# A change to a kernel

A Trainium2 kernel in raw Bass. Each change is traced through the code before it is run; then its result is given, and at the end why.

## The inputs

From the reference program:

~~~python
D_MODEL = 1024
BATCH = 1
SEQ = 256
DEPTH = 2
NORM_EPS = 1e-6
CONV_K = 4
ATTN_HEADS = 8
ATTN_HEAD_DIM = 64
ATTN_WIDTH = ATTN_HEADS * ATTN_HEAD_DIM
DILATED_PATTERNS = ((128, 1), (512, 4), (2048, 16))
ATTN_BLOCK = 128
LRU_WIDTH = D_MODEL // 2
LRU_BLOCKS = 8
LRU_C = 8.0
AB_IN = 3 * ATTN_WIDTH + 2 * LRU_WIDTH
DN_HEADS = 8
DN_HEAD_DIM = 128
DN_WIDTH = DN_HEADS * DN_HEAD_DIM
DN_CHUNK = 64
DN_IN = 4 * DN_WIDTH + 2 * DN_HEADS
XA_HEADS = 4
XA_HEAD_DIM = D_MODEL // XA_HEADS
N_MEM = 256
D_FF = ((8 * D_MODEL // 3 + 127) // 128) * 128
DEPTH_2 = 4
N_MIXERS = 3
CHUNK = 64
RET_HEADS = 4
RET_QK_DIM = D_MODEL // RET_HEADS
RET_V_DIM = 2 * D_MODEL // RET_HEADS
RET_IN = 2 * RET_HEADS * RET_QK_DIM + 2 * RET_HEADS * RET_V_DIM
ROPE_BASE = 10000.0
CONV_WIDTH = 31
GLA_HEADS = 4
GLA_K_DIM = D_MODEL // 2 // GLA_HEADS
GLA_V_DIM = D_MODEL // GLA_HEADS
GLA_IN = 2 * GLA_HEADS * GLA_K_DIM + 2 * GLA_HEADS * GLA_V_DIM
GLA_GATE_RANK = 16
D_FF_2 = 4 * D_MODEL
def setup_inputs(seed=0):
    out = dict(first_inputs(seed))
    for name, value in second_inputs(seed + 1).items():
        if name != "x":
            out[name + "_2"] = value
    return out
def setup_inputs(seed=0):
    import zlib
    import numpy as np
    out = dict(_drawn_inputs(seed))
    spreads = {}
    factors = {'xa_norm': 7.453,
     'xa_mem_norm': 4.996,
     'lru_b_a': 8.0,
     'lru_b_x': 8.0,
     'conv_ln_bias_2': 2.795,
     'ffn2_norm': 3.114,
     'dn_o_norm': 3.157}
    for name, (base, spread) in spreads.items():
        noise = np.random.default_rng([zlib.crc32(name.encode()), seed]).standard_normal(out[name].shape)
        drawn = base * np.exp(spread * noise) if base else spread * noise
        out[name] = jnp.asarray(drawn.astype(out[name].dtype))
    for name, factor in factors.items():
        out[name] = (out[name] * factor).astype(out[name].dtype)
    return out
~~~

## The kernel

This version passes the check below. Parts that the changes do not touch are left out, as marked.

~~~python
from contextlib import ExitStack
import numpy as np
import concourse.bass as bass
from concourse import mybir
NORM_EPS = 1e-6
OUTER = 3
def layout_columns():
    sizes = [("ffn1", 16), ("mix", 16), ("xa", 16), ("xam", 16), ("ffn2", 16), ("fin", 8),
             ("ng", 128), ("cbin", 16), ("cdw", 256), ("cbdw", 8), ("clg", 8), ("clb", 8), ("cbo", 8),
             ("lcw", 16), ("lcb", 4), ("lba", 4), ("lbx", 4), ("lam", 4), ("dcw", 96), ("don", 1),
             ("wab", 128), ("gw1", 256), ("gn", 2), ("alog", 8), ("dtb", 8), ("rdl", 16),
             ("eps", 1), ("invf", 1), ("ident", 128), ("i32", 32)]
    at, out = 0, {}
# ... lines 14 to 17 left out
class Stage:
# ... lines 19 to 26 left out
    def done(self, j):
        return self.at(j, self.kc - 1) + self.width
    def bank(self, j, i=0):
        return (self.turn + j * self.width + i) % 4
    def used(self, j, i=0):
        return (self.turn + j * self.width + i) // 4
APART = {"f2.1.out": 8, "r0.o": 10, "m0.dn": 12, "c.o": 14, "m1.dn": 16, "g.o": 18, "m2.dn": 20, "r3.o": 22, "m3.dn": 24}
def stage_table():
# ... lines 35 to 57 left out
    for name, kc, groups, width in rows:
        outer = 2 if name in ("c.o", "g.o", "xo0", "xo1", "r0.o", "r3.o") else OUTER if name in ("f1.0.in", "r0.q", "c.in", "g.qk", "r3.q") or name.endswith(".up") else 0
# ... lines 60 to 63 left out
class Signal:
    def __init__(self, sem, keys):
        self.sem, self.value, self.given = sem, {}, 0
        for key in keys:
            self.value[key] = len(self.value) + 1
    def __getitem__(self, key):
        return self.value[key]
    def give(self, key):
        self.given += 1
        assert self.value[key] == self.given, key
        return 1
class Tally:
    def __init__(self, sem):
        self.sem, self.n = sem, 0
# ... lines 78 to 80 left out
def build_program(nc, w, pk, cp, xT_in, mem_in, pos_in, out):
# ... lines 82 to 88 left out
    ST, NBLOCKS = stage_table()
    NTILES = w.shape[0]
    assert NBLOCKS == 4 * NTILES
    NRAW, NSPL = 7, 5
    ctx = ExitStack()
    with ctx:
        def sb(name, n, dt=F32):
            return ctx.enter_context(nc.sbuf_tensor(name, [128, n], dt))
        def sem(name):
# ... lines 98 to 110 stand in the diff
        PGS = sb("PG", 24576)
        PG = [PGS[:, i * 2048:(i + 1) * 2048] for i in range(12)]
        CP = sb("CP", 1536)
        MEM, SQ, Y8 = PG[11], PG[8], PG[9]
        RST = sb("RST", 258)
        RTK = RST[:, 256:258]
        RT2 = sb("RT2", 256)
# ... lines 118 to 122 left out
        BK = [ctx.enter_context(nc.psum_tensor(f"B{i}", [128, 512], F32)) for i in range(8)]
# ... lines 124 to 126 left out
        def r3(ap, t=256):
# ... lines 128 to 132 left out
        def hc(j):
            return slice(j * 512, (j + 1) * 512)
        def cc(c):
            return slice(c * 256, (c + 1) * 256)
# ... lines 137 to 145 left out
        s_bank = [sem(f"s_bank{i}") for i in range(8)]
# ... lines 147 to 152 left out
        ones = Signal(sem("s_ones"), ["ones"])
        mem_sq, mem_n = Signal(sem("s_mem_sq"), ["mem"]), Signal(sem("s_mem_n"), ["mem"])
        sq = Signal(sem("s_sq"), [(n, j) for n in range(NN) for j in ((0, 1, 2, "3a", "3b") if n in POST else range(4))])
        acc = Signal(sem("s_acc"), list(range(NN)))
        part_a = Signal(sem("s_part_a"), POST)
        full = Signal(sem("s_full"), [(n, c) for n in (5, 17) for c in range(8)])
# ... lines 159 to 164 stand in the diff
        hid, hid_hi, hid_lo = (Signal(sem(n), hid_keys) for n in ("s_hid", "s_hid_hi", "s_hid_lo"))
        o_keys = [("ab", p) for p in range(4)] + [("x0", p) for p in range(4)] + [("dn", p) for p in range(4)]
        o_keys += [("x1", p) for p in range(4)] + [("r0", p) for p in range(8)] + [("c", p) for p in range(4)]
        o_keys += [("g", p) for p in range(4)] + [("r3", p) for p in range(8)]
        o_hi = Signal(sem("s_o_hi"), o_keys)
        o_lo = Signal(sem("s_o_lo"), [q for q in o_keys if q[0][0] != "x" and q not in (("ab", 0), ("ab", 1))])
# ... lines 171 to 174 left out
        gy = Signal(sem("s_gy"), [("dn", j) for j in range(4)] + [("r0", j) for j in range(4)]
                    + [("g", j) for j in range(4)] + [("r3", j) for j in range(4)])
        fin = Signal(sem("s_fin"), [("dn", 0), ("dn", 2)] + [("r0", j) for j in range(4)] + [("g", 0), ("g", 2)]
                     + [("r3", j) for j in range(4)])
# ... lines 179 to 205 left out
        heads = [("dn", j) for j in range(4)] + [("r0", j) for j in range(4)] + [("g", j) for j in range(4)]
        heads += [("r3", j) for j in range(4)]
        hsq, hz = Signal(sem("s_hsq"), heads), Signal(sem("s_hz"), [key for key in heads if key[0] != "g"])
        hadd = Signal(sem("s_hadd"), [(of, j) for of in ("r0", "r3") for j in range(3)])
# ... lines 210 to 220 left out
        SQUARES = BK[ST["c.in"].bank(4)][:, 0:256]
        HP3 = BIG[:, 0:8 * 288].rearrange("p (c t) -> p c t", t=288)
        def tap_weights(c):
            return (H, PG[11], PG[4], PG[5])[c // 2][:, c % 2 * 1024:c % 2 * 1024 + 1024]
        def shifted(c, n=1):
            at = c % 2 * 1136
            room = PGS[:, 4096:6368] if c // 2 == 2 else BIG[:, 2304 + c // 2 % 3 * 2272:4576 + c // 2 % 3 * 2272]
            return room[:, at:at + n * 1136]
        def tensor_program(p):
            def mm(o, left, right, first=True, final=True):
                return p.matmul(o, left, right, start=first, stop=final, skip_group_check=True)
            def small(key):
                n = len(took)
                b = 4 + n % 3
                if n >= 3:
                    p.wait_ge(s_bank[b], n // 3)
                took[key] = (b, n + 1, n // 3 + 1)
                return BK[b]
            def keep(n):
                x = len(took)
                b = 4 + x % 3
                p.wait_ge(s_bank[b], x // 3)
                for _ in range(n):
                    mm(BK[b][:, 0:256], IDN, PK[:, 0:256])
            def freed(key):
                b, _, value = took[key]
                p.wait_ge(s_bank[b], value)
            def evacuated(name, j, i=0):
                p.wait_ge(s_bank[ST[name].bank(j, i)], ST[name].used(j, i) + 1)
# ... lines 250 to 256 left out
            def multiply(st, j, k, xh, xl, lower=None):
                hi, lo, at = tile(st, j, k)
                if k == 0 and st.used(j):
                    p.wait_ge(s_bank[st.bank(j)], st.used(j))
# ... lines 261 to 282 left out
            def third(o, hi, lo, ws, xh, xl, first, last):
                mm(o, hi[:, ws], xh, first, False)
                mm(o, hi[:, ws], xl, False, False)
                return mm(o, lo[:, ws], xh, False, last)
            late = []
            def multiply_apart(st, k, hi, lo, at, xh, xl):
                if k == 0:
                    p.wait_ge(s_bank[st.bank(3, 1)], st.used(3, 1))
# ... lines 291 to 293 left out
                if k < st.kc - 4:
                    third(ob, hi, lo, wb, xh, xl, k == 0, False).then_inc(s_block, 1)
                    return
                late.append((ob, hi, lo, wb, xh, xl, False, k == st.kc - 1))
                if k == st.kc - 1:
                    a.then_inc(part_a.sem, part_a.give(APART[st.name]))
                    for args in late:
                        third(*args).then_inc(s_block, 1)
                    late.clear()
            def multiply_tok(st, j, k, xh, xl):
                hi, lo, at = tile(st, j, k)
                ws = slice(at, at + 512)
                for tb in range(2):
                    if k == 0 and st.used(j, tb):
                        p.wait_ge(s_bank[st.bank(j, tb)], st.used(j, tb))
# ... lines 309 to 323 left out
            def added(n):
                if n:
                    p.wait_ge(s_bank[7], n)
# ... lines 327 to 366 left out
            def mem_transposes(x):
# ... lines 368 to 370 left out
                tb, q = x // 2, x % 2
# ... lines 372 to 382 left out
            def attn_lru():
                Q, K = PG[2][:, 0:1024], PG[2][:, 1024:2048]
                VV = PG[3][:, 0:1024]
# ... lines 386 to 430 left out
                for half in range(2):
                    bk = small(("abo", half))
                    for ci in range(2):
                        c = 2 * half + ci
                        for par in range(2):
                            i = 4 * par + c
                            f0 = (2 * c + par) * 64
# ... lines 438 to 447 left out
            def cross(layer, n):
                K, VV, Q, SS = PG[0], PG[1], PG[2], PG[3]
                PT = PG[9][:, :].rearrange("p (m h t) -> p m h t", m=2, h=4)
# ... lines 451 to 466 left out
                def values(head):
                    bk = small(("xo", layer, head))
                    freed(("xpt", layer, head))
                    for c in range(2):
                        for mc in range(2):
                            f0 = mc * 1024 + head * 256 + c * 128
# ... lines 473 to 493 left out
            def deltanet():
# ... lines 495 to 630 left out
                for j, k in gemm("xv1a", R67, R67, 0, 2048):
# ... lines 632 to 646 left out
                for j, k in gemm("xv1b", R67, R67, 0, 2048):
# ... lines 648 to 659 left out
                for j, k in gemm("xk1a", R67, R67, 0, 2048):
                    if j == 0 and k in (0, 1):
                        head_sums(2 + k)
                through(gemm("xk1b", R67, R67, 0, 2048))
                for j, k in gemm("dn.o", R45, R45, 0, 2048):
                    if j == 0 and k % 2 == 0:
                        p.wait_ge(o_lo.sem, o_lo["dn", k // 2])
            def mlp(i):
                n = 11 + 4 * i
                through(normed(f"m{i}.up", n))
# ... lines 670 to 676 stand in the diff
                    for jb in range(2):
                        for c in range(2):
                            a0 = (2 * hd + c) * 256
                            t = mm(bk[:, cc(jb)], K[:, a0 + jb * 128:a0 + jb * 128 + 128], Q[:, a0:a0 + 256], c == 0, c == 1)
                    t.then_inc(s_small, 1)
                def head_sums(hd):
# ... lines 683 to 698 left out
                for hd in range(4):
                    for j, k in gemm(f"{r}.g{hd}", R67, R67, 0, 2048):
                        if hd and (j, k) == (1, 0):
                            head_sums(hd - 1)
                    if hd < 3:
                        scores(hd + 1)
                    if hd == 0:
                        for j in range(2):
                            evacuated(r + ".v1", j, 0)
                            evacuated(r + ".v1", j, 1)
# ... lines 709 to 720 stand in the diff
                        head_sums(3)
                    if j == 0 and k % 2 == 0:
                        p.wait_ge(o_lo.sem, o_lo[r, k // 2])
                total(n + 1)
            def conformer():
                Cv, csq = PG[1], PG[10]
# ... lines 727 to 735 left out
                def pivot():
                    freed(("ccv", 0))
                    freed(("ccv", 1))
                    p.wait_ge(s_bank[7], 14)
                    mm(BK[7][:, 0:256], ONES[:, :], Cv[:, cc(0)], True, False)
                    mm(BK[7][:, 0:256], ONES[:, :], Cv[:, cc(1)], False, True).then_inc(c_piv.sem, c_piv.give("sum"))
                def sums():
                    p.wait_ge(c_add.sem, c_add["s"])
                    p.wait_ge(c_pivot.sem, c_pivot["p"])
                    mm(BK[7][:, 0:256], ONES[:, :], SQ[:, 1024:1280], True, False)
# ... lines 746 to 748 left out
                    mm(BK[7][:, 0:256], ONES[:, :], Cv[:, cc(6)], False, False)
# ... lines 750 to 752 left out
                    mm(BK[7][:, 0:256], ONES[:, :], Cv[:, cc(7)], False, True).then_inc(c_sums.sem, c_sums.give(1))
# ... lines 754 to 763 left out
                to_x("c.o", R45, R45, o_lo, "c", 0, 2048)
                total(14)
            def gla():
                VT, PT, XL, T1 = PG[1], PG[8], PG[3], PG[2][0:33, 0:256]
                EC, KE, EE, SB, XC = PG[4], PG[5], PG[9][:, 0:1024], PG[9][:, 1024:2048], BIG[:, 6144:6656]
# ... lines 769 to 774 left out
                def running(d, hp):
                    bk = small(("gcu", d, hp))
                    p.wait_ge(g_sp.sem, g_sp[d])
                    for i in range(2):
                        for tb in range(2):
                            at = (2 * d + tb) * 512 + (2 * hp + i) * 128
                            t = mm(bk[:, i * 256 + tb * 128:i * 256 + tb * 128 + 128], XL[:, at:at + 128],
# ... lines 782 to 806 left out
                def values(hd):
# ... lines 808 to 813 left out
                    for i in range(2):
                        for s in range(2):
                            f0 = s * 1024 + hd * 256 + i * 128
# ... lines 817 to 895 left out
        def vector_program(v):
            def lo(t):
                if t < NTILES:
                    v.wait_ge(s_hi, t + 1)
                    v.tensor_tensor(WL[t % NRAW][:, :], SL[t % NRAW][:, :], WH[t % NSPL][:, :].bitcast(F32),
                                    ALU.subtract).then_inc(s_lo, 1)
            def lo_part(part, needs, gives):
                v.wait_ge(needs, 1)
                v.tensor_tensor(WL[0][:, part], SL[0][:, part], WH[0][:, part].bitcast(F32), ALU.subtract).then_inc(gives, 1)
# ... lines 905 to 953 left out
            def done(name, j):
                v.wait_ge(s_block, ST[name].done(j))
                b = ST[name].bank(j)
                return BK[b], s_bank[b]
            def evacuated(name, j):
                v.wait_ge(s_bank[ST[name].bank(j)], ST[name].used(j) + 1)
            def had(key):
                b, value, _ = took[key]
                v.wait_ge(s_small, value)
                return BK[b], s_bank[b]
            def freed(key):
                b, _, value = took[key]
                v.wait_ge(s_bank[b], value)
            def own():
                v.wait_ge(V.sem, V.n)
            def low(n, c, gain):
                v.wait_ge(h_hi.sem, h_hi[n, c])
                v.scalar_tensor_tensor(R67[:, 2048 + c * 256:2304 + c * 256], X[:, cc(c)], gain(c), R67[:, cc(c)].bitcast(F32),
                                       ALU.mult, ALU.subtract).then_inc(h_lo.sem, h_lo.give((n, c)))
            def out_group(name, j, k, n, scale, gain):
                if j >= 2 and k == (5 if ST[name].outer else 3):
                    add_squares(n, j - 1)
                for x in landed(name, j, k):
                    if name in APART and x == 3:
                        v.wait_ge(part_a.sem, part_a[n])
                        bk = ST[name].bank(3, 0)
                        v.scalar_tensor_tensor(X[:, cc(6)], BK[bk][:, 0:256], scale, X[:, cc(6)], ALU.mult, ALU.add).then_inc(s_bank[bk], 1)
                        add_part_a(n)
                        v.wait_ge(s_block, ST[name].done(3))
                        bk = ST[name].bank(3, 1)
                        v.scalar_tensor_tensor(X[:, cc(7)], BK[bk][:, 0:256], scale, X[:, cc(7)], ALU.mult, ALU.add).then_inc(s_bank[bk], 1)
                        continue
                    bk, free = done(name, x)
                    v.scalar_tensor_tensor(X[:, hc(x)], bk[:, :], scale, X[:, hc(x)], ALU.mult, ALU.add).then_inc(free, 1)
# ... lines 988 to 998 left out
            def hid_low(f, u):
                d = PG[10][:, u % 4 * 512:u % 4 * 512 + 512]
                v.wait_ge(hid_hi.sem, hid_hi[f, u])
                v.tensor_tensor(R03[:, hc(u)], d, RB[:, hc(u)].bitcast(F32), ALU.subtract).then_inc(hid_lo.sem, hid_lo.give((f, u)))
            def scaled_to(name, j, dst, off=0):
                bk, free = done(name, j)
                v.tensor_tensor(r3(dst[:, off + j * 512:off + j * 512 + 512]), r3(bk[:, :]), RB2, ALU.mult).then_inc(free, 1)
# ... lines 1006 to 1087 left out
            def attn_lru(gain):
                Q, K = PG[2], PG[2][:, 1024:2048]
# ... lines 1090 to 1223 left out
            def cross(layer, n, gain):
                Q, SS = PG[2], PG[3]
                mx, sm = RT2[:, 0:8], RT2[:, 8:16]
                name = f"xq{layer}"
                def scores(u):
                    m = mx[:, 2 * u:2 * u + 2]
                    bk, _ = had(("xs", layer, u))
# ... lines 1231 to 1268 left out
            def deltanet(gain):
# ... lines 1270 to 1336 left out
                def eliminate(j):
# ... lines 1338 to 1345 left out
                    v.tensor_tensor(T[:, w_:16, 0:w_], T[:, w_:16, 0:w_], tmp, ALU.subtract).then_inc(V.sem, V.up())
                def invert(lev, r):
                    h = r % 2
                    if r < 2:
# ... lines 1350 to 1352 left out
                        v.tensor_tensor(r3(M1[:, hc(h)], 64), r3(bk[:, :], 64), wide(LV[lev], 8, 64), ALU.mult).then_inc(free, 1)
# ... lines 1354 to 1358 left out
                    if lev == 0:
                        v.tensor_tensor(Y[:, hc(h)], Y[:, hc(h)], bk[:, :], ALU.subtract).then_inc(free, 1)
                        v.tensor_tensor(YT2[:, hc(h)], YT2[:, hc(h)], bk2[:, :], ALU.subtract).then_inc(free2, 1)
                        return
                    v.tensor_tensor(Y[0:64, hc(h)], Y[0:64, hc(h)], bk[0:64, :], ALU.subtract).then_inc(free, 1)
# ... lines 1364 to 1368 left out
                def less_state(q):
                    freed(("duu", q))
                    bk, free = had(("dws", q))
                    v.tensor_tensor(UU[:, hc(q)], UU[:, hc(q)], bk[:, :], ALU.subtract).then_inc(free, 1)
# ... lines 1373 to 1492 left out
                def rest(j):
                    part_lo("dn", j, BIG[:, hc(j)]).then_inc(o_lo.sem, o_lo.give(("dn", j)))
# ... lines 1495 to 1504 left out
            def mlp(i, gain, chunk):
                n, f = 11 + 4 * i, f"m{i}"
                name = f + ".up"
                for j, k in walk_new(name, n, chunk):
                    for x in due(name, j, k, True):
# ... lines 1510 to 1513 left out
                        v.tensor_tensor(r3(d), r3(bk[:, :]), RB2, ALU.mult).then_inc(free, 1)
# ... lines 1515 to 1529 left out
            def rotary(i, j, k):
# ... lines 1531 to 1561 left out
                def log_gamma():
                    v.wait_ge(lgam.sem, lgam[i])
                    v.scalar_tensor_tensor(LG[:, 8:16], pc("rdl", (0 if i == 0 else 1) * 8, 8), 0.0, LG[:, 0:8],
                                           ALU.min, ALU.subtract).then_inc(V.sem, V.up())
# ... lines 1566 to 1586 left out
            def retention(i, gain, chunk):
                n, r = 9 + 4 * i, f"r{i}"
                Q, K = PG[0], PG[1]
                O, GT = BIG[:, 0:4096], BIG[:, 4096:8192]
                C, S, M = PG[4][:, 0:256], PG[4][:, 256:512], PG[5]
                def rotate(src, key):
                    x = src[:, :].rearrange("p (h a t) -> p h a t", a=2, t=256)
                    x1, x2 = x[:, :, 0, :], x[:, :, 1, :]
                    tm = [r3(PG[8][:, 0:1024]), r3(PG[8][:, 1024:2048]), r3(PG[10][:, 0:1024]), r3(PG[10][:, 1024:2048])]
# ... lines 1596 to 1598 left out
                    v.tensor_tensor(x1, tm[0], tm[1], ALU.subtract).then_inc(V.sem, V.up())
                    v.tensor_tensor(x2, tm[2], tm[3], ALU.add).then_inc(rot.sem, rot.give((i, key)))
                for j, k in walk_new(r + ".q", n, chunk):
                    for x in due(r + ".q", j, k, True):
                        if x == 0:
                            v.wait_ge(s_rst, n + 1)
                        scaled_to(r + ".q", x, Q)
                for j, k in walk(r + ".k"):
                    if k == 7:
                        scaled_to(r + ".k", j, K)
                v.wait_ge(trig.sem, trig[i, "c"])
# ... lines 1610 to 1631 stand in the diff
                        v.tensor_tensor(RB[:, 4096 + x * 512:4608 + x * 512], O[:, hc(x)], R03[:, hc(x)].bitcast(F32),
                                        ALU.subtract).then_inc(o_lo.sem, o_lo.give((r, x)))
                scores(0)
# ... lines 1635 to 1640 stand in the diff
                            scaled_to(name, j, GT, hd * 1024)
                    if hd < 3:
                        scores(hd + 1)
                    gated(r, hd, O[:, hd * 1024:(hd + 1) * 1024], GT[:, hd * 1024:(hd + 1) * 1024])
                    if hd < 3:
                        s = PG[10][:, hd % 2 * 1024:hd % 2 * 1024 + 1024]
                        v.tensor_tensor(s[:, 0:512], s[:, 0:512], s[:, 512:1024], ALU.add).then_inc(V.sem, V.up())
# ... lines 1648 to 1653 left out
            def conformer(gain, chunk):
                sg, Cv, csq, pivot = PG[0], PG[1], PG[10], SQ[:, 512:768]
                SA, QA = SQ[:, 1024:1536], SQ[:, 1536:2048]
                def take(c):
                    bk, free = had(("ccv", c))
                    v.scalar_tensor_tensor(Cv[:, cc(c)], bk[:, 0:256], pc("cbdw", c), pivot, ALU.add, ALU.subtract).then_inc(free, 1)
                def less_pivot():
                    v.wait_ge(c_pivot.sem, c_pivot["p"])
                    v.tensor_tensor(r3(Cv[:, 0:512]), r3(Cv[:, 0:512]), wide(pivot, 2, 256), ALU.subtract).then_inc(c_dev.sem, c_dev.give(0))
# ... lines 1663 to 1672 left out
                for j, k in walk_new("c.in", 13, chunk):
# ... lines 1674 to 1680 left out
                    for x in due("c.in", j, k, True):
# ... lines 1682 to 1685 left out
                        bk, free = done("c.in", x)
                        v.tensor_tensor(r3(z), r3(bk[:, :]), RB2, ALU.mult).then_inc(free, 1)
# ... lines 1688 to 1711 left out
                def deviate(q):
                    v.tensor_tensor(r3(Cv[:, hc(q)]), r3(Cv[:, hc(q)]), wide(RT2[:, :], 2, 256),
                                    ALU.subtract).then_inc(V.sem, V.up())
# ... lines 1715 to 1721 left out
                v.scalar_tensor_tensor(SQ[:, 256:512], SQUARES, 1.0 / 1024, SQ[:, 0:256],
                                       ALU.mult, ALU.subtract).then_inc(c_var.sem, c_var.give("v"))
# ... lines 1724 to 1736 left out
            def gla(gain, chunk):
                Q, K, T1 = PG[0][:, 0:1024], PG[0][:, 1024:2048], PG[2][0:32, 0:256]
                RG, O, PT = BIG[:, 0:2048], BIG[:, 2048:4096], PG[8]
                XL, AB_, EC, KE, EE, SB, XC = PG[3], PG[10], PG[4], PG[5], PG[9][:, 0:1024], PG[9][:, 1024:2048], BIG[:, 6144:6656]
# ... lines 1741 to 1756 left out
                def decayed(d):
# ... lines 1758 to 1762 left out
                    v.tensor_tensor(KE[:, ds], KE[:, ds], K, ALU.mult).then_inc(V.sem, V.up())
                    v.scalar_tensor_tensor(EC[:, ds], EC[:, ds], 128.0 ** -0.5, Q, ALU.mult, ALU.mult).then_inc(V.sem, V.up())
# ... lines 1765 to 1799 left out
                def gate(hd):
                    v.wait_ge(V.sem, V.n)
                    v.wait_ge(g_silu.sem, g_silu[hd])
                    v.tensor_tensor(O[:, hc(hd)], O[:, hc(hd)], RG[:, hc(hd)], ALU.mult).then_inc(gy.sem, gy.give(("g", hd)))
                def rest(hd):
                    part_lo("g", hd, O[:, hc(hd)]).then_inc(o_lo.sem, o_lo.give(("g", hd)))
# ... lines 1806 to 1866 left out
        def scalar_program(a):
            def hi(t):
                if t < NTILES:
# ... lines 1870 to 1872 left out
                    a.activation(WH[t % NSPL][:, :], SL[t % NRAW][:, :], ACT.Copy).then_inc(s_hi, 1)
            def hi_part(part, needs, gives):
                a.wait_ge(needs, 16)
                a.activation(WH[0][:, part], SL[0][:, part], ACT.Copy).then_inc(gives, 1)
# ... lines 1877 to 1913 left out
            def done(name, j, i=0):
                a.wait_ge(s_block, ST[name].done(j))
                b = ST[name].bank(j, i)
                return BK[b], s_bank[b]
            def evacuated(name, j):
                a.wait_ge(s_bank[ST[name].bank(j)], ST[name].used(j) + 1)
            def had(key):
                b, value, _ = took[key]
                a.wait_ge(s_small, value)
                return BK[b], s_bank[b]
            def freed(key):
                b, _, value = took[key]
                a.wait_ge(s_bank[b], value)
# ... lines 1927 to 1966 left out
            def tok_to(name, j, dst, scaled):
                for tb in range(2):
                    bk, free = done(name, j, tb)
                    d = dst(tb)
                    if scaled:
                        a.activation(d, bk[:, :], ACT.Copy, scale=RTK[:, tb:tb + 1]).then_inc(free, 1)
                    else:
                        a.activation(d, bk[:, :], ACT.Copy).then_inc(free, 1)
# ... lines 1975 to 2041 left out
            def mem_copy(x):
                tb, q = x // 2, x % 2
# ... lines 2044 to 2060 left out
            def attn_lru(gain):
                VV, GR, OR = PG[3][:, 0:1024], PG[3][:, 1024:2048], PG[9][:, 0:1024]
# ... lines 2063 to 2093 left out
                for par in range(2):
                    for part, (dst, do, dw) in enumerate(((PT0, 0, 256), (PT0, 128, 256), (PT1, 0, 128))):
                        bk, free = had(("pt", par, part))
                        d = dst[:, 4 * par * dw:(4 * par + 4) * dw].rearrange("p (n w) -> p n w", w=dw)[:, :, do:do + 128]
                        a.activation(d, q4(bk[:, :]), ACT.Copy).then_inc(free, 1)
                a.wait_ge(ab_rr.sem, ab_rr["r"])
                a.activation(AA, RR, ACT.Exp)
                a.activation(TH, RR, ACT.Tanh, scale=-1.0).then_inc(ab_th.sem, ab_th.give("t"))
# ... lines 2102 to 2118 left out
            def cross(layer, n, gain):
                SS = PG[3]
                PT = PG[9][:, :].rearrange("p (m h t) -> p m h t", m=2, h=4)
# ... lines 2122 to 2128 left out
                def weights(u):
                    bk, free = had(("xpt", layer, u))
                    a.activation(PT[:, :, u, :], r3(bk[:, :]), ACT.Copy).then_inc(free, 1)
# ... lines 2132 to 2154 left out
            def sd_of(key, dst, width, scale):
                bk, free = had(key)
                a.activation(dst, bk[:, 0:width], ACT.Copy, scale=scale).then_inc(free, 1)
            def inverse_root(sd, key):
                a.activation(sd, sd, ACT.Ln, bias=pc("eps")).then_inc(A.sem, A.up())
                a.wait_ge(A.sem, A.n)
                a.activation(sd, sd, ACT.Exp, scale=-0.5).then_inc(fin.sem, fin.give(key))
            def deltanet(gain):
# ... lines 2163 to 2170 left out
                def taps(g):
                    c, at = (8, 0, 16)[g // 4] + 2 * (g % 4), place(g)
                    evacuated(f"dn.{'kqv'[g // 4]}", g % 4)
                    for half in range(2):
                        t = a.activation(BIG[:, at + half * 256:at + half * 256 + 256], xp[g % 2][:, half, 3:259], ACT.Copy,
                                         scale=pc("dcw", (c + half) * 4 + 3))
# ... lines 2177 to 2186 left out
                def spread(g):
                    bk, free = had(("l2", g))
                    a.activation(PG[3][:, hc(g % 4)], bk[:, :], ACT.Copy).then_inc(free, 1)
# ... lines 2190 to 2197 left out
                def exp_sd(x):
                    for y in range(2):
                        s = PG[3][:, y * 1024:(y + 1) * 1024]
                        a.wait_ge(A.sem, A.n - 1 + y)
                        a.activation(s, s, ACT.Exp, scale=-0.5).then_inc(dn_sd.sem, dn_sd.give(HALVES[2 * x + y]))
# ... lines 2203 to 2209 left out
                def log_gates():
# ... lines 2211 to 2213 left out
                    a.activation(u_, u_, ACT.Exp, scale=-1.0).then_inc(A.sem, A.up())
# ... lines 2215 to 2217 left out
                def mem_high(c):
                    a.wait_ge(s_block, ST["dn.v"].at(3, c) + 1)
# ... lines 2220 to 2222 left out
                def output(q):
                    bk, free = had(("do", q))
                    a.activation(r3(BIG[:, 0:2048])[:, q % 2 * 4:q % 2 * 4 + 4, q // 2 * 128:q // 2 * 128 + 128],
                                 q4(bk[:, :]), ACT.Copy).then_inc(free, 1)
                def corner(r):
                    h = r % 2
                    bk, free = had((("dm", "dyt")[r // 2], 2, h))
                    if r < 2:
                        a.activation(M1[64:128, hc(h)], bk[64:128, :], ACT.Copy).then_inc(free, 1)
                    else:
                        a.activation(q4(YT[0:64, h * 1024:(h + 1) * 1024])[:, :, 64:128], r3(bk[0:64, :], 64), ACT.Copy,
                                     scale=-1.0).then_inc(free, 1)
                def solved(key, q, d):
                    bk, free = had((key, q))
                    a.activation(d[:, hc(q)], bk[:, :], ACT.Copy).then_inc(free, 1)
                def beside(x):
                    if x in (12, 127) or x % 8 == 0 and (8 < x < 72 or x > 96):
                        taps({12: 0, 127: 11}.get(x, x // 8 - (1 if x < 72 else 5)))
                    if x == 13:
                        a.wait_ge(s_rst, 6)
                        bk, free = had("dab")
                        for tb in range(2):
                            t = a.activation(AB[:, tb * 16:(tb + 1) * 16], bk[:, tb * 16:(tb + 1) * 16], ACT.Copy,
                                             scale=RTK[:, tb:tb + 1])
# ... lines 2247 to 2251 left out
                    if x == 20:
                        a.wait_ge(dn_g.sem, dn_g["g"])
                        a.activation(q4(PG[1][:, :]), AB[:, 32:48].unsqueeze(2).broadcast_to([128, 16, 128]),
                                     ACT.Copy).then_inc(dn_wide.sem, dn_wide.give("g"))
                    if x == 27:
                        bk, free = had("dgc")
                        a.activation(GC, bk[:, 0:16], ACT.Copy).then_inc(free, 1)
                    if 30 <= x < 34:
                        bk, free = had(("drw", x - 30))
                        a.activation(RW[:, hc(x - 30)], bk[:, :], ACT.Copy).then_inc(free, 1)
# ... lines 2262 to 2275 left out
                    if x in (59, 62, 63, 64):
                        q = (59, 62, 63, 64).index(x)
                        bk, free = had(("dlt", q))
                        a.activation(LT[:, hc(q)], bk[:, :], ACT.Copy).then_inc(free, 1)
# ... lines 2280 to 2298 left out
                def squared(hd):
                    a.activation(PG[9][:, hc(hd)], BIG[:, hc(hd)], ACT.Square).then_inc(hsq.sem, hsq.give(("dn", hd)))
# ... lines 2301 to 2312 left out
                tok_to("xv1a", 0, lambda tb: PG[1][:, tb * 1024:tb * 1024 + 512], False)
# ... lines 2314 to 2335 left out
                tok_to("xv1b", 0, lambda tb: PG[1][:, tb * 1024 + 512:tb * 1024 + 1024], False)
                def finish(j0):
# ... lines 2338 to 2341 left out
                    inverse_root(PG[8][:, j0 * 512:j0 * 512 + 1024], ("dn", j0))
                def finished(j):
                    a.wait_ge(gy.sem, gy["dn", j])
                    part_hi("dn", j, BIG[:, hc(j)])
# ... lines 2346 to 2359 left out
            def mlp(i, gain, chunk):
                n, f = 11 + 4 * i, f"m{i}"
                for j, k in walk_new(f + ".up", n, chunk):
                    for x in due(f + ".up", j, k, True):
                        a.wait_ge(hid.sem, hid[f, x])
                        a.activation(RB[:, hc(x)], PG[10][:, x % 4 * 512:x % 4 * 512 + 512],
                                     ACT.Copy).then_inc(hid_hi.sem, hid_hi.give((f, x)))
# ... lines 2367 to 2370 left out
            def rotary(i, j, k):
# ... lines 2372 to 2376 left out
                if j == 1 and k == 1:
# ... lines 2378 to 2380 left out
                    a.activation(LG[:, 0:8], LG[:, 0:8], ACT.Exp, scale=-1.0).then_inc(A.sem, A.up())
                    a.wait_ge(A.sem, A.n)
                    a.activation(LG[:, 0:8], LG[:, 0:8], ACT.Ln, bias=1.0).then_inc(lgam.sem, lgam.give(i))
                if j == 1 and k in (7, 11, 15, 19):
                    hd = (k - 7) // 4
                    a.wait_ge(dec.sem, dec[i, hd])
# ... lines 2387 to 2393 stand in the diff
                    pass
# ... lines 2395 to 2407 stand in the diff
                        a.activation(R03[:, hc(x)], O[:, hc(x)], ACT.Copy).then_inc(o_hi.sem, o_hi.give((r, x)))
# ... lines 2409 to 2414 stand in the diff
                            finish(k // 4)
                        if hd and (j, k) == (0, 7):
                            sd(hd - 1)
                        if k == 7:
                            silu_of(name, j, GT, hd * 1024)
                    for vp in range(2):
                        bk, free = had((r, "o", hd, vp))
                        a.activation(O[:, hc(2 * hd + vp)], bk[:, :], ACT.Copy).then_inc(free, 1)
# ... lines 2423 to 2426 left out
                    a.activation(PG[10][:, hd % 2 * 1024:hd % 2 * 1024 + 1024], O[:, hd * 1024:(hd + 1) * 1024],
# ... lines 2428 to 2436 left out
            def conformer(gain, chunk):
# ... lines 2438 to 2441 left out
                def square_of(c, n):
                    at = slice(c * 256, (c + n) * 256)
                    a.activation(csq[:, at], Cv[:, at], ACT.Square).then_inc(c_sq.sem, c_sq.give(c))
                for j, k in walk_new("c.in", 13, chunk):
# ... lines 2446 to 2455 left out
                    if (j, k) == (6, 5):
                        a.wait_ge(c_piv.sem, c_piv["sum"])
                        a.activation(pivot, BK[7][:, 0:256], ACT.Copy, scale=1.0 / 256).then_inc(c_pivot.sem, c_pivot.give("p"))
# ... lines 2459 to 2470 left out
                a.activation(RT2[:, :], BK[7][:, 0:256], ACT.Copy, scale=1.0 / 1024)
                a.activation(SQ[:, 0:256], BK[7][:, 0:256], ACT.Square, scale=1.0 / 1024).then_inc(c_mean.sem, c_mean.give("m"))
# ... lines 2473 to 2475 left out
                a.activation(RST[:, 0:256], SQ[:, 256:512], ACT.Exp, scale=-0.5).then_inc(c_rstd.sem, c_rstd.give("r"))
# ... lines 2477 to 2483 left out
                for j, k in to_post("c.o", 14, gains("cbo")):
                    pass
                return post_norm(14, gain)
            def gla(gain, chunk):
                VT, RG, O, PT = PG[1], BIG[:, 0:2048], BIG[:, 2048:4096], PG[8]
                XL, AB_, EC, KE, FT = PG[3], PG[10], PG[4], PG[5], PG[2][:, 1056:1088]
# ... lines 2490 to 2495 left out
                def exps(d):
# ... lines 2497 to 2499 left out
                    a.activation(half, half, ACT.Exp, scale=-1.0).then_inc(A.sem, A.up())
# ... lines 2501 to 2504 left out
                def decays(d, hp):
# ... lines 2506 to 2510 left out
                    a.activation(EC[:, at:at + 512], bk[:, :], ACT.Exp, scale=-1.0 / 16).then_inc(free, 1)
                def far(hp):
                    bk, free = had(("gd", hp))
                    a.activation(r3(PT[:, hp * 1024:(hp + 1) * 1024], 512)[:, :, 128:384], r3(bk[:, :]), ACT.Copy).then_inc(free, 1)
                def values(hd):
                    bk, free = had(("go", hd))
                    a.activation(PG[3][:, hc(hd)], bk[:, :], ACT.Square).then_inc(hsq.sem, hsq.give(("g", hd)))
                    a.activation(O[:, hc(hd)], bk[:, :], ACT.Copy).then_inc(free, 1)
# ... lines 2519 to 2587 left out
        def sync_program(s):
# ... lines 2589 to 2595 left out
            def blocks_of_16(t):
                if t == T0 + 21:
                    for q in range(4):
                        b, _, value = took["dkk", q]
                        s.wait_ge(s_bank[b], value)
# ... lines 2601 to 2641 left out
            for t in range(NTILES):
                if t in again:
                    x, name = again[t]
                    s.wait_ge(s_block, ST[name].done(3))
# ... lines 2646 to 2667 left out
        def _(e):
            tensor_program(e)
        @block_.vector
        def _(e):
            vector_program(e)
        @block_.scalar
        def _(e):
            scalar_program(e)
        @block_.sync
        def _(e):
# ... lines 2678 to 2742 left out
        at, n = cols[name]
# ... lines 2744 to 2818 left out
~~~

## The check

Each version is built for the chip and then run in the instruction-level simulator with its race detector on. The run must end, and the outputs must be finite and agree with the reference within bounds. A version can fail by a data race, a semaphore race, a deadlock, NaN or inf, wrong values, a read of memory that it has not written, or a refusal by the build. The simulator fills memory that was never written with NaN and refuses most reads of bytes that still belong to an earlier tile. The race detector takes semaphore waits and drains, with what follows from them, as order. Queue order serves between TensorE's matmuls and transposes, except in the row-tile case below; on another engine it does not order a compute instruction's write after an earlier compute instruction's read, whatever the distance. It also counts as data races, when nothing orders them, two engines on one PSUM bank and 32-partition quadrant, reads included; two matmuls from different row tiles of one tiling mode into one bank and quadrant; and two Pool instructions in which different Q7 cores both read or both write the same 16 partitions, the cores being counted from each operand's start partition. A wait on an engine's compute instruction covers its earlier compute instructions. Most reads of SBUF or PSUM bytes last written under another tensor's name are refused, padding included.

## Change 1, to the kernel above

~~~diff
--- before.py
+++ after.py
@@ -98,13 +98,15 @@
             return ctx.enter_context(nc.semaphore(name))
         XG = sb("XG", 2064)
         X = XG[:, 16:2064]
+        with nc.sbuf_tensor("RH", [128, 2048], F32R) as RH:
+            pass
         H = sb("H", 2048)
         sb("ROOM0", 48)
         with ExitStack() as names:
             WL = [names.enter_context(nc.sbuf_tensor(f"WL{i}", [128, 1024], F32R)) for i in range(NRAW)]
             names.enter_context(nc.sbuf_tensor("ROOM", [128, 16], F32))
-            RB, R03, R45, R67 = (names.enter_context(nc.sbuf_tensor(n, [128, c], F32R))
-                                 for n, c in (("RB", 8192), ("R03", 8192), ("R45", 4096), ("R67", 4096)))
+            RB, R03, R45, R67, R89, _, R11 = (names.enter_context(nc.sbuf_tensor(n, [128, c], F32R)) for n, c in (
+                ("RB", 8192), ("R03", 8192), ("R45", 4096), ("R67", 4096), ("R89", 4096), ("R10", 2048), ("R11", 2048)))
         SL = [sb(f"SL{i}", 1024) for i in range(NRAW)]
         sb("ROOM1", 16)
         BIG = sb("BIG", 8192)
@@ -159,6 +161,12 @@
         h_hi = Signal(sem("s_h_hi"), [(n, c) for n in PRE for c in range(8)])
         h_lo = Signal(sem("s_h_lo"), [(n, c) for n in PRE for c in range(8)])
         xn = Signal(sem("s_xn"), [(n, c) for n in POST for c in range(8)])
+        ret_v = [(r, half, j, tb) for r in ("r0", "r3") for half in range(2) for j in range(2) for tb in range(2)]
+        ret_p = [(r, hd) for r in ("r0", "r3") for hd in range(4)]
+        v_hi = Signal(sem("s_v_hi"), ret_v)
+        p_hi, p_lo = Signal(sem("s_p_hi"), ret_p), Signal(sem("s_p_lo"), ret_p)
+        VH, VL = (R03[:, 4096:6144], R03[:, 6144:8192]), (R11, RH)
+        PH, PL = R89[:, 0:2048], R89[:, 2048:4096]
         hid_keys = [(f, u) for f in ("f1.0", "f2.0", "f1.1", "f2.1") for u in range(11)]
         hid_keys += [(f"m{i}", u) for i in range(4) for u in range(16)]
         silu = Signal(sem("s_silu"), hid_keys[:44])
@@ -670,7 +678,7 @@
                 to_x(f"m{i}.dn", RB, R03, hid_lo, f"m{i}")
                 total(n + 1)
             def retention(i):
-                Q, K, VT = PG[0], PG[1], (PG[2], PG[3])
+                Q, K = PG[0], PG[1]
                 n, r = 9 + 4 * i, f"r{i}"
                 def scores(hd):
                     bk = small((r, "s", hd))
@@ -709,12 +717,12 @@
                     for vp in range(2):
                         bk = small((r, "o", hd, vp))
                         if vp == 0:
-                            freed((r, "s", hd))
+                            p.wait_ge(p_lo.sem, p_lo[r, hd])
                         for i2 in range(2):
                             f0 = hd * 512 + (2 * vp + i2) * 128
                             for jb in range(2):
-                                at = hd * 512 + jb * 256
-                                t = mm(bk[:, cc(i2)], VT[jb][:, f0:f0 + 128], PG[9][:, at:at + 256], jb == 0, jb == 1)
+                                at = slice(hd * 512 + jb * 256, hd * 512 + jb * 256 + 256)
+                                t = third(bk[:, cc(i2)], VH[jb], VL[jb], slice(f0, f0 + 128), PH[:, at], PL[:, at], jb == 0, jb == 1)
                         t.then_inc(s_small, 1)
                 for j, k in gemm(r + ".o", R03, RB, 0, 4096):
                     if (j, k) == (0, 4):
@@ -1610,22 +1618,34 @@
                 for x in range(4):
                     evacuated(r + ".q", x)
                 rotate(Q, "q")
+                def values_low(half, j):
+                    name, at = f"{r}.v{half}", slice(half * 1024 + j * 512, half * 1024 + j * 512 + 512)
+                    for tb in range(2):
+                        b = ST[name].bank(j, tb)
+                        v.wait_ge(v_hi.sem, v_hi[r, half, j, tb])
+                        v.scalar_tensor_tensor(VL[tb][:, at], BK[b][:, :], RTK[:, tb:tb + 1], VH[tb][:, at].bitcast(F32),
+                                               ALU.mult, ALU.subtract).then_inc(s_bank[b], 1)
                 for j, k in walk(r + ".v0"):
-                    pass
+                    if k == 7:
+                        values_low(0, j)
                 for x in range(4):
                     evacuated(r + ".k", x)
                 rotate(K, "k")
                 for j, k in walk(r + ".v1"):
-                    pass
+                    if k == 7:
+                        values_low(1, j)
                 def scores(hd):
                     v.wait_ge(decx.sem, decx[i, hd])
                     bk, free = had((r, "s", hd))
                     v.scalar_tensor_tensor(PG[9][:, hc(hd)], bk[:, :], 1.0 / 16, M[:, hc(hd)], ALU.mult, ALU.mult).then_inc(free, 1)
+                def weights_low(hd):
+                    v.wait_ge(p_hi.sem, p_hi[r, hd])
+                    v.tensor_tensor(PL[:, hc(hd)], PG[9][:, hc(hd)], PG[8][:, hc(hd)], ALU.subtract).then_inc(p_lo.sem, p_lo.give((r, hd)))
                 def finish(hd):
                     v.wait_ge(hz.sem, hz[r, hd])
                     v.wait_ge(fin.sem, fin[r, hd])
                     for c in range(4 * hd, 4 * hd + 4):
-                        t = v.scalar_tensor_tensor(O[:, cc(c)], O[:, cc(c)], 1.0, PG[8][:, cc(hd)], ALU.mult, ALU.mult)
+                        t = v.scalar_tensor_tensor(O[:, cc(c)], O[:, cc(c)], 1.0, PG[4][:, cc(hd)], ALU.mult, ALU.mult)
                     t.then_inc(gy.sem, gy.give((r, hd)))
                     for x in (2 * hd, 2 * hd + 1):
                         v.wait_ge(o_hi.sem, o_hi[r, x])
@@ -1635,6 +1655,8 @@
                 for hd in range(4):
                     name = f"{r}.g{hd}"
                     for j, k in walk(name):
+                        if (j, k) == (0, 3):
+                            weights_low(hd)
                         if hd == 3 and j == 0 and k in (1, 5):
                             finish(k // 4)
                         if k == 7:
@@ -2387,7 +2409,7 @@
                     a.activation(M[:, hc(hd)], M[:, hc(hd)], ACT.Exp).then_inc(decx.sem, decx.give((i, hd)))
             def retention(i, gain, chunk):
                 n, r = 9 + 4 * i, f"r{i}"
-                VT, O, GT = (PG[2], PG[3]), BIG[:, 0:4096], BIG[:, 4096:8192]
+                O, GT = BIG[:, 0:4096], BIG[:, 4096:8192]
                 for j, k in walk_new(r + ".q", n, chunk):
                     pass
                 for j, k in walk(r + ".k"):
@@ -2395,13 +2417,17 @@
                 for half in range(2):
                     name = f"{r}.v{half}"
                     for j, k in walk(name):
-                        if k == 7:
-                            tok_to(name, j, lambda tb: VT[tb][:, half * 1024 + j * 512:half * 1024 + j * 512 + 512], True)
+                        if k != 7:
+                            continue
+                        for tb in range(2):
+                            bk, _ = done(name, j, tb)
+                            a.activation(VH[tb][:, half * 1024 + j * 512:half * 1024 + j * 512 + 512], bk[:, :], ACT.Copy,
+                                         scale=RTK[:, tb:tb + 1]).then_inc(v_hi.sem, v_hi.give((r, half, j, tb)))
                 def sd(hd):
-                    sd_of((r, "n", hd), PG[8][:, cc(hd)], 256, 1.0 / 512)
+                    sd_of((r, "n", hd), PG[4][:, cc(hd)], 256, 1.0 / 512)
                 def finish(hd):
                     freed((r, "n", hd))
-                    inverse_root(PG[8][:, cc(hd)], (r, hd))
+                    inverse_root(PG[4][:, cc(hd)], (r, hd))
                     a.wait_ge(gy.sem, gy[r, hd])
                     a.wait_ge(s_small, took[r, "s", 3][1])
                     for x in (2 * hd, 2 * hd + 1):
@@ -2409,6 +2435,9 @@
                 for hd in range(4):
                     name = f"{r}.g{hd}"
                     for j, k in walk(name):
+                        if (j, k) == (0, 0):
+                            freed((r, "s", hd))
+                            a.activation(PH[:, hc(hd)], PG[9][:, hc(hd)], ACT.Copy).then_inc(p_hi.sem, p_hi.give((r, hd)))
                         if hd == 3 and j == 0 and k in (1, 5):
                             if k == 1:
                                 logs()
~~~

### Trace

1. Hunks in order.
 - Allocation: adds `RH` (2048 F32R, scope closed at once, before `H`), and `R89`, an unnamed `R10`, and `R11` after `R67`.
 - Signals: adds `s_v_hi` (16 keys), `s_p_hi` and `s_p_lo` (8 each), and the views `VH`, `VL`, `PH`, `PL`.
 - Tensor `retention`: drops `VT`. The output matmuls wait on `p_lo` and use `third` over VH/VL and PH/PL.
 - Vector `retention`: adds `values_low` and `weights_low`. `finish` reads PG[4] instead of PG[8].
 - Scalar `retention`: writes `VH` with no bank release, moves the deviations to PG[4], and writes `PH` at (0, 0) of each g walk.

2. Where do the new names lie? The names stack holds WL 7*1024 = 7168, ROOM 16, RB 8192, R03 8192, R45 4096, R67 4096, R89 4096, R10 2048 and R11 2048, which is 39952 floats. After it closes, the printed allocations start at the same place: SL 7168, ROOM1 16, BIG 8192, PGS 24576, again 39952. The code's own pairing (R03 with PG[0..3], R45 with PG[4..5], R67 with PG[6..7]) fits this. So R89[:, 0:2048] is PG[8], R89[:, 2048:4096] is PG[9], R10 is PG[10] and R11 is PG[11]. `RH` closes before `H` of equal size opens, so they share bytes. Kept space does not grow, so no sum is needed.

3. Is `third` legal here? It reads `hi[:, ws]`, `lo[:, ws]`, `xh` and `xl`. VH[jb] is an R03 slice 2048 wide, VL[jb] is R11 or RH, and PH and PL are R89. All are F32R in SBUF. With f0 up to 3*512 + 384 = 1920, the slice ends at 2048, in range. PH's slice ends at 1536 + 256 + 256 = 2048. `first` is jb == 0 and `last` is jb == 1, so one group of six matmuls per 256 columns. The i2 = 1 group opens in the same bank only after the i2 = 0 group is complete, so clearing the bits harms nothing.

4. Does the value path balance its banks? Before, `tok_to` gave one `s_bank` increment per (j, tb). Now the scalar engine gives only `v_hi`, and `values_low` gives one `.then_inc(s_bank[b], 1)` after waiting `v_hi[r, half, j, tb]`. The count is unchanged: for half 0, j 0, both tb; likewise the rest. `give` order is half, j, tb, matching the key list: 1, 2, 3, 4 for v0, 5 to 8 for v1, 9 to 16 for r3. The two engines read one bank one after the other, with the wait between, so there is no bank conflict.

5. Are the values complete before the first output matmul? At hd == 0 the tensor program calls `evacuated(r + ".v1", j, 0)` and `(…, 1)`, now met by the vector engine after the low part. A wait on an engine's compute instruction covers its earlier compute instructions, so the v0 lows are covered too, and the highs are covered through `v_hi`. The reads use the names of the writes: R03, R11, RH. VL[0] and VH[1] are written in full over half 0 and 1, j 0 and 1: columns 0 to 2047.

6. Does anything deadlock? v1 group 0 may need a bank released by `values_low(0, 0)`. That runs in the vector walk at (0, 7), needing only `v_hi`, given by the scalar engine at its own (0, 7). For weights: scores → `s_bank` release → scalar at g{hd} (0, 0) waits `freed((r, "s", hd))`, gives `p_hi`; the vector at (0, 3) waits it, gives `p_lo`; the tensor engine waits `p_lo` after the g{hd} blocks and `scores(hd + 1)` matmuls. The vector's own scores(0) comes before its walk, so no printed cycle appears.

7. Is moving the deviations to PG[4] safe? `C, S` are PG[4][:, 0:512], last read by `rotate(K, "k")`. The first write is `sd(0)` at hd 1, (0, 7), after `had((r, "n", 0))`, whose sums follow work from the vector engine's `gated` and adds, all behind rotate. `finish` writes and reads under PG. This closes by those waits, save for left-out lines in `head_sums`.

8. The PH write: scalar `a.activation(PH[:, hc(hd)], PG[9][:, hc(hd)], ACT.Copy)`. Its source is PG[9], last written by `v.scalar_tensor_tensor(PG[9][:, hc(hd)], ...)`, under name PG, ordered by `freed`. The destination bytes are PG[8], earlier rotate scratch; the wait on the vector's scores covers those reads. At hd = 0 the bytes of columns 0 to 511 are now last written under the name R89.

9. The low part then reads `PG[9][:, hc(hd)], PG[8][:, hc(hd)]`. Is the second operand a read under the right name? For hd = 0, `v.wait_ge(p_hi.sem, p_hi[r, 0])` passes only after the scalar write through R89, so PG[8][:, 0:512] is certainly last written as R89 and is read as PG. Neighbouring code with the same purpose reads by the writer's name: `RB[:, hc(u)].bitcast(F32)`, `R03[:, hc(x)].bitcast(F32)`, `R67[...].bitcast(F32)`, and `values_low` reads `VH[tb][:, at].bitcast(F32)`. Here the alias is used instead. The arithmetic would be right, since the bytes are the same, but the check refuses this read of bytes last written under another tensor's name. Nothing printed between `p_hi` and this read could write PG[8] again under PG without destroying PH.

10. Remaining place: PL overwrites PG[9][:, hc(hd)] in the same instruction that reads it. The two access patterns coincide element for element, and the scalar read of that slice precedes `p_hi`. The next scores write goes to slice hd + 1. So PG[9] itself is read under its own name each time. In r3 the scores rewrite PG[9] under PG first.

11. Does H hold anything live during retention? The lines which use H outside `tap_weights` are left out. The conformer comes later than r0 and must refill H under its own name; the filling lines are left out too. This stays open but comes after step 9 in time for any later H read.

12. Weighing: the certain fault, on every schedule, is the first `weights_low(0)` of r0, a PG-named read of bytes that R89 wrote just before. It is an ownership refusal and not a race, because `p_hi` orders the two. Nothing printed fails before it. The forecast is a refused read in the simulator at r0, head 0.

Verdict before the run: it reads memory that it has not written, or goes out of bounds (chance of passing: 5 in 100).

### Result

The version read memory that it had not written, or went out of bounds.

~~~text
RuntimeError: Attempt to read data for sbuf tensor PG (id: 34) accessed memory that's potentially conflicting with
  - R89 (line 108, 
~~~

## Trying a fix

Step 9 found this fault. The message's PG (id 34) is the operand `PG[8][:, hc(hd)]` in `weights_low`; R89 is the tensor allocated on line 108, after which the text is cut. The repair must read through `PH`; no other printed line shares the slip.

~~~diff
--- before.py
+++ after.py
@@ -1641,5 +1641,5 @@
                 def weights_low(hd):
                     v.wait_ge(p_hi.sem, p_hi[r, hd])
-                    v.tensor_tensor(PL[:, hc(hd)], PG[9][:, hc(hd)], PG[8][:, hc(hd)], ALU.subtract).then_inc(p_lo.sem, p_lo.give((r, hd)))
+                    v.tensor_tensor(PL[:, hc(hd)], PG[9][:, hc(hd)], PH[:, hc(hd)].bitcast(F32), ALU.subtract).then_inc(p_lo.sem, p_lo.give((r, hd)))
                 def finish(hd):
                     v.wait_ge(hz.sem, hz[r, hd])
~~~

The subtraction now reads R89's bytes under R89's own name, with the `bitcast(F32)` that `values_low` uses. Address, wait on `p_hi`, counts and space stay as they were. What remains open is a fault that the refusal hid: likely the writes of the conformer's tap weights into H, PG[4] or PG[11], whose lines are left out, could race with the new uses. A pass is more likely than not. Chance of passing: 77 in 100.

The patched version passed the check.

The pass confirms that the reported read was the `PG[8]` operand in `weights_low`; it was not run on a chip. The patch quiets the check by naming the writer's tensor: the program reads the same bytes after the same wait, and no order is added or part of the change given up. The forecast's fear about the tap-weight writes was a guess at left-out lines, and no such fault appeared.

## Why change 1 failed

The rule that decides the case is the check's own: most reads of bytes last written under another tensor's name are refused, and this operand's read is one of them. Before the change, the printed retention lines wrote the deviations to `PG[8]` and read them there, both under `PG`, and the weights stayed in `PG[9]`, so no second name came in.

On a chip only addresses count, by the code: the operand is the same float32 word either way, and `p_hi` orders the pair. Only the checker objects; the chip was not run.

The trace in hindsight. Step 9 decided it, on the layout in step 2, and both hold. Step 6 (no cycle), step 7 (deviations moved to `PG[4]`) and step 11 (`RH` over `H`) rested partly on left-out lines. The patched version keeps all three and passes, so the check found no deadlock, race or refused read there; that says nothing about the chip. Step 12 places the refusal at `r0`, head 0; the message shows no instruction, but the one-line patch pins the line.

To carry over. When a change writes an overlaid buffer through a second tensor name, list every later read of those bytes and check that it uses the name under which they were last written, including the reader that subtracts the rounded copy.
